# A change to a kernel

A Trainium2 kernel in Tile for eight cores. Each change is traced through the code before it is run; then its result is given, and at the end why.

## The inputs

From the reference program:

~~~python
D_MODEL = 2048
BATCH = 1
SEQ = 256
DEPTH = 2
HEAD_DIM = 128
N_MIX_HEADS = D_MODEL // HEAD_DIM
A_HEADS = 3 * N_MIX_HEADS // 4
A_WIDTH = A_HEADS * HEAD_DIM
B_GROUPS = N_MIX_HEADS - A_HEADS
B_GROUP_DIM = HEAD_DIM
B_WIDTH = B_GROUPS * B_GROUP_DIM
EVEN_IN_WIDTH = 3 * A_WIDTH + B_WIDTH
DILATED_CONFIGS = ((128, 1), (512, 4), (2048, 16))
C_HEADS = D_MODEL // (2 * HEAD_DIM)
C_QK_WIDTH = C_HEADS * 2 * HEAD_DIM
C_V_DIM = 2 * HEAD_DIM
ODD_IN_WIDTH = 2 * C_QK_WIDTH + C_HEADS * C_V_DIM
D_FF = 4 * D_MODEL
NUM_BUCKETS = 32
MAX_DISTANCE = 1024
BIAS_HEADS = A_HEADS + C_HEADS
Q_BLOCK = 128
NORM_EPS = 1e-6
NEG_INF = -1e30
N_EVEN = (DEPTH + 1) // 2
N_ODD = DEPTH // 2
kernel_name = "hybrid_dilated_fourier_diffattn_encoder"
_drawn_inputs = setup_float32
def setup_float32(seed: int = 0) -> dict:
    key = jax.random.key(0)
    ks = jax.random.split(key, 20)
    f32 = jnp.float32
    nrm = lambda k, shape, s: jax.random.normal(k, shape, f32) * s
    return {
        'x': nrm(ks[0], (BATCH, SEQ, D_MODEL), 1.0),
        'norm_mix_g': 1.0 + nrm(ks[1], (DEPTH, D_MODEL), 0.02),
        'norm_ffn_g': 1.0 + nrm(ks[2], (DEPTH, D_MODEL), 0.02),
        'norm_final_g': 1.0 + nrm(ks[3], (D_MODEL,), 0.02),
        'rel_bias_table': nrm(ks[4], (NUM_BUCKETS, BIAS_HEADS), 0.3),
        'w_in_even': nrm(ks[5], (N_EVEN, D_MODEL, EVEN_IN_WIDTH), D_MODEL ** -0.5),
        'w_fnet': nrm(ks[6], (N_EVEN, B_GROUPS, B_GROUP_DIM, B_GROUP_DIM), B_GROUP_DIM ** -0.5),
        'w_out_even': nrm(ks[7], (N_EVEN, D_MODEL, D_MODEL), D_MODEL ** -0.5),
        'w_qkv_odd': nrm(ks[8], (N_ODD, D_MODEL, ODD_IN_WIDTH), D_MODEL ** -0.5),
        'lambda_q1': nrm(ks[9], (N_ODD, HEAD_DIM), 0.1),
        'lambda_k1': nrm(ks[10], (N_ODD, HEAD_DIM), 0.1),
        'lambda_q2': nrm(ks[11], (N_ODD, HEAD_DIM), 0.1),
        'lambda_k2': nrm(ks[12], (N_ODD, HEAD_DIM), 0.1),
        'subln_g': 1.0 + nrm(ks[13], (N_ODD, C_V_DIM), 0.02),
        'w_out_odd': nrm(ks[14], (N_ODD, D_MODEL, D_MODEL), D_MODEL ** -0.5),
        'w_ff1': nrm(ks[15], (DEPTH, D_MODEL, D_FF), D_MODEL ** -0.5),
        'w_ff2': nrm(ks[16], (DEPTH, D_FF, D_MODEL), 0.5 * D_FF ** -0.5),
    }
def setup_float32(seed=0):
    import zlib
    import numpy as np
    out = dict(_drawn_inputs(seed))
    spreads = {}
    factors = {'norm_mix_g': 3.287,
     'norm_ffn_g': 3.589,
     'norm_final_g': 8.68,
     'lambda_q1': 3.092,
     'subln_g': 35.814,
     'lambda_q2': 3.531}
    for name, (base, spread) in spreads.items():
        noise = np.random.default_rng([zlib.crc32(name.encode()), seed]).standard_normal(out[name].shape)
        drawn = base * np.exp(spread * noise) if base else spread * noise
        out[name] = __import__('jax').numpy.asarray(drawn.astype(out[name].dtype))
    for name, factor in factors.items():
        out[name] = (out[name] * factor).astype(out[name].dtype)
    return out
def setup_inputs():
    return {k: jnp.asarray(v).astype(jnp.bfloat16) for k, v in setup_float32(0).items()}
~~~

## The kernel

This version passes the check below. Parts that the changes do not touch are left out, as marked.

~~~python
import math
import ml_dtypes
import numpy as np
import concourse.bass as bass
from concourse import mybir
BF = mybir.dt.bfloat16
F32 = mybir.dt.float32
HF = mybir.dt.float16
AF = mybir.ActivationFunctionType
OP = mybir.AluOpType
AX = mybir.AxisListType.X
D = 2048
EPS = 1e-6
GS = 16.0
FS = 4.0
# ... lines 16 to 19 left out
QSCALE = 1.0 / math.sqrt(128.0)
# ... lines 21 to 27 left out
def _bucket(rel):
    half, exact = 16, 8
    n = np.abs(rel)
    nf = np.maximum(n, 1).astype(np.float32)
    large = exact + (np.log(nf / np.float32(exact)) / np.float32(math.log(1024 / exact)) * np.float32(half - exact)).astype(np.int32)
    large = np.minimum(large, half - 1)
    return np.where(rel > 0, half, 0) + np.where(n < exact, n, large)
def _consts():
# ... lines 36 to 52 left out
    ident = np.eye(128)
    flip = np.eye(128)[::-1]
    big = np.concatenate([ident, cc, sc, cs, sn], axis=1).astype(np.float16)
    idfl = np.concatenate([ident, flip], axis=1).astype(bf)
    hsel = np.zeros((2, 128, 2), np.float32)
    hsel[0, :, 1] = 1.0
    hsel[1, :, 0] = 1.0
    return big, idfl, onehot.astype(bf), np.stack([lnc] * 12 + [0 * lnc] * 8).astype(np.float32), hsel
def kernel(tc, ins, outs):
# ... lines 62 to 67 left out
    hsel_d = nc.inline_tensor(hsel_np, name="hselc")
    x = ins["x"][0]
    w_in = ins["w_in_even"][0]
    w_qkv = ins["w_qkv_odd"][0]
    SYNC = mybir.DependencyInfo(mybir.DependencyClass.Sync, mybir.DependencyReason.DATA)
    from contextlib import ExitStack
    with ExitStack() as es:
# ... lines 75 to 89 stand in the diff
        nc.vector.memset(zer[:], 0.0)
        def mma(out, lhsT, rhs, start, stop):
            nc.tensor.matmul(out, lhsT, rhs, start=start, stop=stop, skip_group_check=True)
        bulk = []
        def bulk_dma(out, in_, depth=4):
            d = nc.sync.dma_start(out=out, in_=in_)
            if len(bulk) >= depth:
                tc.add_manual_dep(d.ins, bulk[-depth].ins.name, SYNC, reason="bulk depth")
            bulk.append(d)
            return d
        xs = A.tile([128, 2, 2048], BF, name="xs", tag="xs")
# ... lines 101 to 106 left out
        idfl = A.tile([128, 256], BF, name="idfl")
        nc.scalar.dma_start(out=idfl[:], in_=idfl_d[:])
        identb = idfl[:, 0:128]
        flip = idfl[:, 128:256]
        rows0 = A.tile([16, 128], BF, name="rows0")
# ... lines 112 to 114 left out
        tab = A.tile([32, 20], BF, name="tab")
        nc.gpsimd.dma_start(out=tab[:], in_=ins["rel_bias_table"][:])
        oneh = A.tile([32, 512], BF, name="oneh")
# ... lines 118 to 120 left out
        wq = [W.tile([128, 8, 256], BF, name=f"wq{i}", tag=f"wq{i}") for i in range(2)]
        wk = W.tile([128, 16, 256], BF, name="wk", tag="wk")
        wv = W.tile([128, 16, 256], BF, name="wv", tag="wv")
# ... lines 124 to 126 left out
        for j in range(4):
            ks = slice(j * 4, j * 4 + 4)
            bulk_dma(wq[j // 2][:, (j % 2) * 4:(j % 2) * 4 + 4, :], w_in_v[:, ks, bass.ds(colq, 256)], 5)
            bulk_dma(wk[:, ks, :], w_in_v[:, ks, bass.ds(col0 + 1536, 256)], 5)
            if j < 2:
                load_x(j + 2)
        for j in range(4):
            ks = slice(j * 4, j * 4 + 4)
            bulk_dma(wv[:, ks, :], w_in_v[:, ks, bass.ds(col0 + 3072, 256)], 4)
        gpid = nc.gpsimd.partition_id()
        gpf = nc.gpsimd.snap((gpid >> 2) & (gpid >> 1))
        big = A.tile([128, 1408], HF, name="big")
        bulk_dma(big[:], big_d[:])
        xo = A.tile([128, 2, 256], BF, name="xo")
        bulk_dma(xo[:], xv[:, :, bass.ds(pid * 256, 256)])
        ident = big[:, 0:128]
        ccos = big[:, 128:256]
        csin = big[:, 256:384]
        onesb = A.tile([128, 1], BF, name="onesb")
        nc.vector.memset(onesb[:], 1.0)
        identf = A.tile([128, 128], F32, name="identf")
        onesf = A.tile([128, 128], F32, name="onesf")
        nc.vector.memset(onesf[:], 1.0)
        warm = bank()
# ... lines 151 to 153 left out
        nc.gpsimd.tensor_copy(identf[:], identb)
        rp0 = bank(BF)
        nc.tensor.transpose(rp0[:, 0:16], rows0[:], idfl[0:16, 0:16])
        nc.vector.tensor_scalar(gm0[:], rp0[:, 0:16], 1.0 / GS, None, op0=OP.mult)
        ssq0 = A.tile([128, 2], F32, name="ssq0")
        ssqp = A.tile([128, 2, 4], F32, name="ssqp")
        xT = A.tile([128, 16, 256], HF, name="xT")
        junk = A.tile([128, 512], BF, name="junk", tag="ojk")
        junk2 = A.tile([128, 512], BF, name="junk2")
        def transpose_x(kq):
            tps = [bank(BF), bank(BF)]
            for k in range(4):
                for t in range(2):
                    kk = kq * 4 + k
                    c0 = (k // 2) * 256 + t * 128
                    nc.tensor.transpose(tps[k % 2][:, c0:c0 + 128], xs[:, t, kk * 128:(kk + 1) * 128], identb)
            for k in range(4):
                kk = kq * 4 + k
                tp = tps[k % 2][:, (k // 2) * 256:(k // 2 + 1) * 256]
                if k % 2 == 0:
                    nc.vector.tensor_scalar(xT[:, kk, :], tp, gm0[:, kk:kk + 1], None, op0=OP.mult)
                else:
                    nc.scalar.activation(xT[:, kk, :], tp, AF.Copy, scale=gm0[:, kk:kk + 1])
        def ssq_x(kq):
# ... lines 178 to 184 stand in the diff
                for c, nm in enumerate("qk"):
                    for k in range(kq * 4, kq * 4 + 4):
                        w = wq[k // 8][:, k % 8, sl * 128:(sl + 1) * 128] if nm == "q" else wk[:, k, sl * 128:(sl + 1) * 128]
                        mma((b1, b2)[sl][:, c * 256:(c + 1) * 256], w, xT[:, k, :], k == 0 and c == 0, k == 15)
        def proj_v(kq):
            for t in range(2):
                for k in range(kq * 4, kq * 4 + 4):
                    nc.tensor.matmul(bv[t][:, 0:256], xT[:, k, t * 128:(t + 1) * 128], wv[:, k, :], start=(k == 0), stop=(k == 15))
        toep = A.tile([128, 3, 384], BF, name="toep")
        epsg = A.tile([128, 1], F32, name="epsg")
        nc.vector.memset(epsg[:], EPS / (GS * GS))
        eps1 = A.tile([128, 1], F32, name="eps1")
        nc.vector.memset(eps1[:], EPS)
        def bias_tables():
            fps = bank()
            nc.tensor.matmul(fps[0:20, :], tab[:], oneh[:], start=True, stop=True)
            fsb = A.tile([20, 512], BF, name="fsb")
            nc.vector.tensor_tensor(fsb[:], fps[0:20, :], lnc[:], op=OP.add)
            fd = DP.tile([20, 512], BF, name="fd")
# ... lines 204 to 206 left out
            nc.gpsimd.dma_start(out=toep[:, 0:2], in_=src)
            fa = fd[bass.ds(gpid + 12, 1), 0:1]
            src = bass.AP(tensor=fa.tensor, offset=fa.offset, ap=[[1, 128], [1, 384]])
            nc.gpsimd.dma_start(out=toep[:, 2], in_=src)
        transpose_x(0)
        ssq_x(0)
# ... lines 213 to 244 stand in the diff
        rows = A.tile([14, 128], BF, name="rows")
        nc.gpsimd.dma_start(out=rows[0:2, :], in_=ins["norm_ffn_g"][0, bass.ds(gpid * 256, 256)].rearrange("(k p) -> k p", p=128))
        nc.gpsimd.dma_start(out=rows[2:4, :], in_=ins["norm_mix_g"][1, bass.ds(gpid * 256, 256)].rearrange("(k p) -> k p", p=128))
        nc.gpsimd.dma_start(out=rows[4:6, :], in_=ins["norm_ffn_g"][1, bass.ds(gpid * 256, 256)].rearrange("(k p) -> k p", p=128))
        nc.gpsimd.dma_start(out=rows[6:8, :], in_=ins["norm_final_g"][bass.ds(gpid * 256, 256)].rearrange("(k p) -> k p", p=128))
        nc.gpsimd.dma_start(out=rows[8:10, :], in_=ins["subln_g"][0].rearrange("(k p) -> k p", p=128))
        for i, nm in enumerate(("lambda_q1", "lambda_q2", "lambda_k1", "lambda_k2")):
            nc.gpsimd.dma_start(out=rows[10 + i:11 + i, :], in_=ins[nm][:])
        hsel = A.tile([128, 2], F32, name="hsel")
        nc.gpsimd.dma_start(out=hsel[:], in_=hsel_d[bass.ds(nc.s_assert_within(gpf, 0, 1), 1), :, :].rearrange("a p c -> p (a c)"))
        gfr = A.tile([128, 256], BF, name="gfr")
        nc.gpsimd.dma_start(out=gfr[:], in_=ins["norm_final_g"][bass.ds(gpid * 256, 256)].partition_broadcast(128))
        proj_qk(3)
        fw = bank()
# ... lines 259 to 261 left out
        wcs = A.tile([128, 512], HF, name="wcs")
        nc.scalar.activation(wcs[:], fw[:], AF.Copy, scale=math.sqrt(128.0) / math.sqrt(256.0 * 128.0))
        xres = A.tile([128, 2, 256], F32, name="xres")
        gc = A.tile([128, 14], F32, name="gc")
        nlam = A.tile([128, 1], F32, name="nlam")
        gsub = A.tile([128, 2], F32, name="gsub")
        def small_consts():
            rp = bank(BF)
            nc.tensor.transpose(rp[:, 0:14], rows[:], idfl[0:14, 0:14])
            nc.vector.tensor_copy(gc[:], rp[:, 0:14])
            nc.vector.tensor_scalar(gc[:, 0:8], gc[:, 0:8], 1.0 / GS, None, op0=OP.mult)
            lp = A.tile([128, 2], F32, name="lp")
            nc.vector.tensor_tensor(lp[:], gc[:, 10:12], gc[:, 12:14], op=OP.mult)
            lps = bank()
            nc.tensor.matmul(lps[:, 0:2], onesf[:], lp[:], start=True, stop=True)
            le = A.tile([128, 2], F32, name="le")
            nc.scalar.activation(le[:], lps[:, 0:2], AF.Exp)
            nc.vector.tensor_tensor(nlam[:], le[:, 1:2], le[:, 0:1], op=OP.subtract)
            nc.vector.tensor_scalar(nlam[:], nlam[:], -LAM_INIT, None, op0=OP.add)
            nc.vector.tensor_scalar(gsub[:], gc[:, 8:10], 1.0 - LAM_INIT, None, op0=OP.mult)
            rb = bank(BF)
            for cb in range(2):
                for t in range(2):
                    nc.tensor.transpose(rb[:, cb * 256 + t * 128:cb * 256 + (t + 1) * 128], xo[:, t, cb * 128:(cb + 1) * 128], identb)
            nc.vector.tensor_copy(xres[:].rearrange("p a b -> p (a b)"), rb[:, 0:512])
        def gather(out, in_, stream):
            with tc.collective(replica_groups=GROUPS, shared_outs=[out], sems=1, stream=stream) as cc:
                inc = cc.remote_dma_broadcast_einops(out, in_, remote_sem=cc.sems[0], repeat="R p f -> S p R f")
                cc.wait_inc(cc.sems[0], inc, acquire=[out])
        def alltoall(out, in_, stream):
            with tc.collective(replica_groups=GROUPS, shared_outs=[out], sems=1, stream=stream) as cc:
                inc = cc.remote_dma_broadcast_einops(out, in_, remote_sem=cc.sems[0], rearrange="R P S F -> S P R F")
                cc.wait_inc(cc.sems[0], inc, acquire=[out])
        def load_wout(name):
            w = W.tile([128, 16, 256], BF, name="wout", tag="wout")
# ... lines 297 to 300 left out
        def load_ff1(l):
            ts = {}
            v = ins["w_ff1"][l].rearrange("(r cb p) c -> cb p r c", cb=2, p=128)
            for cb in range(2):
                for j in range(8):
                    t = W.tile([128, 1024], BF, name=f"f1_{cb}_{j}", tag=f"f1_{cb}_{j}")
# ... lines 307 to 309 left out
        def load_ff2(l):
            ts = []
            v = ins["w_ff2"][l].rearrange("(k p) c -> p k c", p=128)
            for j in range(8):
                t = W.tile([128, 2048], BF, name=f"f2_{j}", tag=f"f2_{j}")
                for hf in range(2):
                    bulk_dma(t[:, hf * 1024:(hf + 1) * 1024], v[:, j, hf * 1024:(hf + 1) * 1024])
                ts.append(t)
            return ts
# ... lines 319 to 620 stand in the diff
            b = bank()
            for r in range(8):
                nc.tensor.matmul(b[:, 0:256], ident, rc[:, r, :], start=(r == 0), stop=(r == 7))
            xf = A.tile([128, 256], F32, name=f"xf{t}", tag=f"xf{t}")
            nc.vector.tensor_tensor(xf[:], b[:, 0:256], xtok[:, t, :], op=OP.add)
            st = A.tile([128, 129], F32, name=f"st{t}")
            fj = A.tile([128, 256], BF, name=f"fj{t}", tag="ojk")
            nc.scalar.activation(fj[:], xf[:], AF.Square, accum_out=st[:, 128:129])
            nc.vector.scalar_tensor_tensor(st[:, 0:128].bitcast(HF), xf[:], 1.0 / GS, gfr[:], op0=OP.mult, op1=OP.mult)
            gf = A.tile([128, 8, 129], F32, name=f"gf{t}", tag=f"gx{t}")
            gather(gf[:], st[:], "ab"[t])
            ss = A.tile([128, 1], F32, name=f"ssf{t}")
            nc.vector.tensor_reduce(ss[:], gf[:, :, 128:129].rearrange("p r o -> p (r o)"), axis=AX, op=OP.add)
            lg = A.tile([128, 1], F32, name=f"lgf{t}")
            nc.scalar.activation(lg[:], ss[:], AF.Ln, scale=1.0 / (D * GS * GS), bias=epsg[:])
            rf = A.tile([128, 1], F32, name=f"rf{t}")
            nc.scalar.activation(rf[:], lg[:], AF.Exp, scale=-0.5)
            for hf in range(2):
# ... lines 639 to 642 stand in the diff
~~~

## The check

Each version is built for the chip and then run in the instruction-level simulator with its race detector on. The run must end, and the outputs must be finite and agree with the reference within bounds. A version can fail by a data race, a semaphore race, a deadlock, NaN or inf, wrong values, a read of memory that it has not written, or a refusal by the build. The simulator fills memory that was never written with NaN and refuses most reads of bytes that still belong to an earlier tile. Tile gives a tile its slot at its first write; tiles of one tag take their slots in the order in which the code first writes them, while other ready work may be reordered; a deadlock over slots is found when the kernel is built.

## Change 1, to the kernel above

~~~diff
--- before.py
+++ after.py
@@ -75,15 +75,16 @@
         es.enter_context(nc.allow_non_contiguous_dma(reason="small loads"))
         W = es.enter_context(tc.sbuf_pool(name="W", bufs=1))
         A = es.enter_context(tc.sbuf_pool(name="A", bufs=1))
-        PP = es.enter_context(tc.psum_pool(name="P", bufs=4))
-        PA = es.enter_context(tc.psum_pool(name="PA", bufs=1))
+        PP = es.enter_context(tc.psum_pool(name="P", bufs=1))
         es.enter_context(tc.manual_schedule(engines={mybir.EngineType.PE}))
         DP = es.enter_context(tc.tile_pool(name="DR", bufs=1, space=bass.MemoryType.DRAM))
+        rot = [0]
+        def bk(i, dt=F32):
+            n = 512 if dt == F32 else 1024
+            return PP.tile([128, n], dt, name="bank", tag=f"b{i}")
         def bank(dt=F32):
-            n = 512 if dt == F32 else 1024
-            return PP.tile([128, n], dt, name="bank", tag="bank")
-        def accs():
-            return [PA.tile([128, 512], F32, name="acc", tag=f"acc{i}") for i in range(4)]
+            rot[0] = (rot[0] + 1) % 4
+            return bk(4 + rot[0], dt)
         head = ExitStack()
         head.enter_context(tc.manual_schedule(engines={mybir.EngineType.DVE, mybir.EngineType.Activation, mybir.EngineType.Pool}))
         zer = A.tile([128, 128], HF, name="zer")
@@ -178,7 +179,7 @@
             cs_ = slice(kq * 512, (kq + 1) * 512)
             nc.scalar.activation(junk[:], xs[:, 0, cs_], AF.Square, accum_out=ssqp[:, 0, kq:kq + 1])
             nc.vector.scalar_tensor_tensor(junk2[:], xs[:, 1, cs_], 1.0, xs[:, 1, cs_], op0=OP.mult, op1=OP.mult, accum_out=ssqp[:, 1, kq:kq + 1])
-        b1, b2, bv0, bv1_ = accs()
+        b1, b2, bv0, bv1_ = [bk(i) for i in range(4)]
         bv = (bv0, bv1_)
         def proj_qk(kq):
             for sl in range(2):
@@ -213,32 +214,31 @@
         transpose_x(1)
         bias_tables()
         ssq_x(1)
+        proj_qk(0)
         transpose_x(2)
         ssq_x(2)
+        proj_qk(1)
         transpose_x(3)
         ssq_x(3)
         nc.vector.tensor_reduce(ssq0[:].rearrange("p (t o) -> p t o", o=1), ssqp[:], axis=AX, op=OP.add)
-        proj_qk(0)
-        proj_qk(1)
-        def rstd_of(ssum, nm):
-            lg = A.tile([128, 2], F32, name="lg" + nm)
+        proj_qk(2)
+        def rstd_of(ssum, nm, n=2):
+            lg = A.tile([128, n], F32, name="lg" + nm)
             nc.scalar.activation(lg[:], ssum, AF.Ln, scale=1.0 / (D * GS * GS), bias=epsg[:])
-            r = A.tile([128, 2], F32, name="r" + nm)
+            r = A.tile([128, n], F32, name="r" + nm)
             nc.scalar.activation(r[:], lg[:], AF.Exp, scale=-0.5)
             return r
-        def rep_of(r, nm):
-            dg = A.tile([128, 2, 128], F32, name="dg" + nm, tag="dg")
-            for t in range(2):
+        def rep_of(r, nm, n=2):
+            dg = A.tile([128, n, 128], F32, name="dg" + nm, tag=f"dg{n}")
+            for t in range(n):
                 nc.vector.tensor_scalar(dg[:, t, :], identb, r[:, t:t + 1], None, op0=OP.mult)
             b = bank()
-            for t in range(2):
-                nc.tensor.matmul(b[:, t * 128:(t + 1) * 128], onesf[:], dg[:, t, :], start=True, stop=True)
-            R = A.tile([128, 256], F32, name="R" + nm, tag="Rrep")
-            nc.vector.tensor_copy(R[:], b[:, 0:256])
+            nc.tensor.matmul(b[:, 0:n * 128], onesf[:], dg[:].rearrange("p t c -> p (t c)"), start=True, stop=True)
+            R = A.tile([128, n * 128], F32, name="R" + nm, tag=f"R{n}" if n == 2 else "R" + nm[-1])
+            nc.vector.tensor_copy(R[:], b[:, 0:n * 128])
             return R
         r0 = rstd_of(ssq0[:], "0")
         R0 = rep_of(r0, "0")
-        proj_qk(2)
         head.close()
         wf = A.tile([128, 2, 128], BF, name="wf")
         nc.gpsimd.dma_start(out=wf[:], in_=ins["w_fnet"][0, bass.ds((gpid & 1) * 2, 2)].rearrange("g p c -> p g c"))
@@ -319,302 +319,291 @@
         wout0 = load_wout("w_out_even")
         ff1_0 = load_ff1(0)
         ff2_0 = load_ff2(0)
-        def logits(hd, qT, kT):
-            S = [bank(), bank()]
-            for t in range(2):
-                nc.tensor.matmul(S[t][:, 0:256], flip, toep[:, hd, 128 - t * 128:384 - t * 128], start=True, stop=False)
-                nc.tensor.matmul(S[t][:, 0:256], qT[:, t * 128:(t + 1) * 128], kT, start=False, stop=True)
-            return S
+        def logits(b, hd, t, q, k):
+            nc.tensor.matmul(b[:, 0:256], flip, toep[:, hd, 128 - t * 128:384 - t * 128], start=True, stop=False)
+            nc.tensor.matmul(b[:, 0:256], q, k, start=False, stop=True)
+            return b
         def softmax(S, nm, mul=None):
-            nm_ = A.tile([128, 2], F32, name="nm" + nm)
-            p = A.tile([128, 2, 256], HF, name="p" + nm)
-            s = A.tile([128, 2], F32, name="s" + nm)
-            rs = A.tile([128, 2], F32, name="rs" + nm)
-            dg = A.tile([128, 2, 128], HF, name="dgs" + nm)
-            for t in range(2):
-                nc.vector.tensor_reduce(nm_[:, t:t + 1], S[t][:, 0:256], axis=AX, op=OP.max, negate=True)
-            for t in range(2):
-                nc.scalar.activation(p[:, t, :], S[t][:, 0:256], AF.Exp, bias=nm_[:, t:t + 1], accum_out=s[:, t:t + 1])
-            for t in range(2):
-                nc.vector.reciprocal(rs[:, t:t + 1], s[:, t:t + 1])
-                if mul is None:
-                    nc.vector.tensor_scalar(dg[:, t, :], identb, rs[:, t:t + 1], None, op0=OP.mult)
-                else:
-                    nc.vector.tensor_scalar(dg[:, t, :], identb, rs[:, t:t + 1], mul, op0=OP.mult, op1=OP.mult)
+            mx = A.tile([128, 1], F32, name="mx" + nm)
+            p = A.tile([128, 256], HF, name="p" + nm)
+            sm = A.tile([128, 1], F32, name="sm" + nm)
+            rs = A.tile([128, 1], F32, name="rs" + nm)
+            dg = A.tile([128, 128], HF, name="sd" + nm)
+            nc.vector.tensor_reduce(mx[:], S[:, 0:256], axis=AX, op=OP.max, negate=True)
+            nc.scalar.activation(p[:], S[:, 0:256], AF.Exp, bias=mx[:], accum_out=sm[:])
+            nc.vector.reciprocal(rs[:], sm[:])
+            if mul is None:
+                nc.vector.tensor_scalar(dg[:], identb, rs[:], None, op0=OP.mult)
+            else:
+                nc.vector.tensor_scalar(dg[:], identb, rs[:], mul, op0=OP.mult, op1=OP.mult)
             return p, dg
-        def transpose_part(bs, p, dg, first=True, last=True):
+        def transpose_into(b, parts):
             for jb in range(2):
-                for t in range(2):
-                    mma(bs[jb][:, t * 128:(t + 1) * 128], p[:, t, jb * 128:(jb + 1) * 128], dg[:, t, :], first and t == 0, last)
-        def evac_pT(bs, nm):
-            pT = A.tile([128, 2, 256], HF, name="pT" + nm)
-            nc.vector.tensor_copy(pT[:, 0, :], bs[0][:, 0:256])
-            nc.scalar.copy(pT[:, 1, :], bs[1][:, 0:256])
-            return pT
-        def transposed(part, nm):
-            bs = [bank(), bank()]
-            transpose_part(bs, *part)
-            return evac_pT(bs, nm)
-        def qk_evac(b, R, nm):
-            q = A.tile([128, 256], HF, name="q" + nm)
-            k = A.tile([128, 256], HF, name="k" + nm)
-            nc.vector.scalar_tensor_tensor(q[:], b[:, 0:256], QSCALE, R[:], op0=OP.mult, op1=OP.mult)
-            nc.vector.tensor_tensor(k[:], b[:, 256:512], R[:], op=OP.mult)
-            return q, k
-        def v_evac(b, r, nm):
-            v = A.tile([128, 2, 256], HF, name="v" + nm)
-            nc.scalar.activation(v[:, 0, :], b[0][:, 0:256], AF.Copy, scale=r[:, 0:1])
-            nc.vector.tensor_scalar(v[:, 1, :], b[1][:, 0:256], r[:, 1:2], None, op0=OP.mult)
-            return v
-        q1, k1 = qk_evac(b1, R0, "a")
-        q2, k2 = qk_evac(b2, R0, "b")
+                for i, (p, dg) in enumerate(parts):
+                    nc.tensor.matmul(b[:, jb * 128:(jb + 1) * 128], p[:, jb * 128:(jb + 1) * 128], dg[:], start=(i == 0), stop=(i == len(parts) - 1))
+        def two(ap):
+            return ap.rearrange("p (a c) -> p a c", a=2)
+        def tok(t):
+            return slice(t * 128, (t + 1) * 128)
+        qs, ks_ = [], []
+        for sl, b in enumerate((b1, b2)):
+            q = A.tile([128, 256], HF, name=f"q0{sl}")
+            k = A.tile([128, 256], HF, name=f"k0{sl}")
+            nc.vector.scalar_tensor_tensor(q[:], b[:, 0:256], QSCALE, R0[:], op0=OP.mult, op1=OP.mult)
+            nc.vector.tensor_tensor(k[:], b[:, 256:512], R0[:], op=OP.mult)
+            qs.append(q)
+            ks_.append(k)
         proj_v(0)
-        S1 = logits(0, q1, k1[:])
-        p1, d1 = softmax(S1, "a")
-        S2 = logits(1, q2, k2[:])
-        p2, d2 = softmax(S2, "b")
+        sms = []
+        for sl in range(2):
+            Ss = [logits(bank(), sl, t, qs[sl][:, tok(t)], ks_[sl][:]) for t in range(2)]
+            sms.append([softmax(Ss[t], f"0{sl}{t}") for t in range(2)])
         proj_v(1)
         proj_v(2)
         fas = []
-        for i, q in enumerate((q1, q2)):
+        for i, q in enumerate(qs):
             fb = bank()
             for t in range(2):
-                nc.tensor.matmul(fb[:, t * 256:(t + 1) * 256], q[:, t * 128:(t + 1) * 128], wcs[:, i * 256:(i + 1) * 256], start=True, stop=True)
+                nc.tensor.matmul(fb[:, t * 256:(t + 1) * 256], q[:, tok(t)], wcs[:, i * 256:(i + 1) * 256], start=True, stop=True)
             fs = A.tile([128, 2, 256], HF, name=f"fas{i}")
             if i == 0:
                 nc.vector.tensor_copy(fs[:].rearrange("p a b -> p (a b)"), fb[:])
             else:
                 nc.scalar.copy(fs[:].rearrange("p a b -> p (a b)"), fb[:])
             fas.append(fs)
-        pT1 = transposed((p1, d1), "a")
-        pT2 = transposed((p2, d2), "b")
-        so = [A.tile([128, 256], HF, name=f"so{i}", tag=f"so{i}") for i in range(2)]
-        go = [A.tile([128, 8, 256], HF, name=f"go{i}", tag=f"go{i}") for i in range(2)]
+        pTs = []
+        for sl in range(2):
+            pT = A.tile([128, 2, 2, 128], HF, name=f"pT0{sl}")
+            for t in range(2):
+                b = bank()
+                transpose_into(b, [sms[sl][t]])
+                if t == 0:
+                    nc.vector.tensor_copy(pT[:, t].rearrange("p a b -> p (a b)"), b[:, 0:256])
+                else:
+                    nc.scalar.copy(pT[:, t].rearrange("p a b -> p (a b)"), b[:, 0:256])
+            pTs.append(pT)
         ob = bank()
         for sl in range(2):
             for i, (t, tr) in enumerate(((0, 0), (0, 1), (1, 0), (1, 1))):
                 off = 384 + tr * 512 + t * 256
                 nc.tensor.matmul(ob[:, sl * 256:(sl + 1) * 256], fas[sl][:, t, tr * 128:(tr + 1) * 128], big[:, off:off + 256], start=(i == 0), stop=(i == 3))
-        obs = A.tile([128, 512], F32, name="obs")
-        nc.vector.tensor_scalar(obs[:], ob[:], hsel[:, 0:1], None, op0=OP.mult)
+        obs = A.tile([128, 2, 2, 128], F32, name="obs")
+        nc.vector.tensor_scalar(obs[:].rearrange("p s t c -> p (s t c)"), ob[:], hsel[:, 0:1], None, op0=OP.mult)
         proj_v(3)
-        v0 = v_evac(bv, r0, "0")
-        for sl, pT in enumerate((pT1, pT2)):
+        v0 = A.tile([128, 2, 256], HF, name="v0")
+        nc.scalar.activation(v0[:, 0, :], bv[0][:, 0:256], AF.Copy, scale=r0[:, 0:1])
+        nc.vector.tensor_scalar(v0[:, 1, :], bv[1][:, 0:256], r0[:, 1:2], None, op0=OP.mult)
+        go = [A.tile([128, 8, 256], HF, name=f"go{i}", tag=f"go{i}") for i in range(2)]
+        for t in range(2):
             o = bank()
-            for jb in range(2):
-                nc.tensor.matmul(o[:, 0:256], v0[:, jb, sl * 128:(sl + 1) * 128], pT[:, jb, :], start=(jb == 0), stop=(jb == 1))
-            nc.vector.scalar_tensor_tensor(so[sl][:], o[:, 0:256], hsel[:, 1:2], obs[:, sl * 256:(sl + 1) * 256], op0=OP.mult, op1=OP.add)
-            gather(go[sl][:], so[sl][:], "ab"[sl])
+            for sl in range(2):
+                for jb in range(2):
+                    nc.tensor.matmul(o[:, tok(sl)], v0[:, jb, tok(sl)], pTs[sl][:, t, jb, :], start=(jb == 0), stop=(jb == 1))
+            so = A.tile([128, 256], HF, name=f"so{t}", tag=f"so{t}")
+            nc.vector.scalar_tensor_tensor(two(so[:]), two(o[:, 0:256]), hsel[:, 1:2], obs[:, :, t, :], op0=OP.mult, op1=OP.add)
+            gather(go[t][:], so[:], "ab"[t])
         small_consts()
         wq1v = w_qkv.rearrange("(r cb p) c -> cb p r c", cb=2, p=128)
         wqkv1 = {}
         def load_qkv1():
-            wqkv1["q"] = W.tile([128, 16, 256], BF, name="w1q", tag="wk")
-            wqkv1["k"] = W.tile([128, 16, 256], BF, name="w1k", tag="wv")
-            wqkv1["v", 0] = W.tile([128, 8, 256], BF, name="w1v0", tag="wq0")
-            wqkv1["v", 1] = W.tile([128, 8, 256], BF, name="w1v1", tag="wq1")
-            for cb in range(2):
-                for s3, nm in enumerate(("q", "k", "v")):
+            wqkv1["k"] = W.tile([128, 16, 256], BF, name="w1k", tag="wk")
+            wqkv1["q", 0] = W.tile([128, 8, 256], BF, name="w1q0", tag="wq0")
+            wqkv1["q", 1] = W.tile([128, 8, 256], BF, name="w1q1", tag="wq1")
+            wqkv1["v"] = W.tile([128, 16, 256], BF, name="w1v", tag="wv")
+            for s3, nm in ((1, "k"), (0, "q"), (2, "v")):
+                for cb in range(2):
                     for jh in range(2):
-                        if nm == "v":
-                            dst = wqkv1["v", cb][:, jh * 4:(jh + 1) * 4, :]
+                        if nm == "q":
+                            dst = wqkv1["q", cb][:, jh * 4:(jh + 1) * 4, :]
                         else:
                             dst = wqkv1[nm][:, cb * 8 + jh * 4:cb * 8 + (jh + 1) * 4, :]
                         bulk_dma(dst, wq1v[cb, :, jh * 4:(jh + 1) * 4, bass.ds(pid * 256 + s3 * 2048, 256)])
+        def wqkv(nm, kt):
+            return wqkv1["q", kt // 8][:, kt % 8, :] if nm == "q" else wqkv1[nm][:, kt, :]
         gx = [A.tile([128, 8, 256], HF, name=f"gx{i}", tag=f"gx{i}") for i in range(2)]
-        def scaled_residual(gcol, nm):
-            xg = A.tile([128, 2, 256], F32, name=f"xg{nm}", tag="xg")
+        def xt(t, kt):
+            return gx[t][:, kt % 8, tok(kt // 8)]
+        xg = A.tile([128, 2, 256], F32, name="xg")
+        def scaled_residual(gcol, t):
             for cb in range(2):
-                nc.vector.tensor_scalar(xg[:, cb, :], xres[:, cb, :], gc[:, gcol + cb:gcol + cb + 1], None, op0=OP.mult)
-            return xg
-        def residual(cb, ps, gcol, nm, xg):
-            g = gc[:, gcol + cb:gcol + cb + 1]
-            sx = A.tile([128, 256], HF, name=f"sx{nm}{cb}", tag=f"sx{cb}")
-            nc.vector.scalar_tensor_tensor(sx[:], ps, g, xg[:, cb, :], op0=OP.mult, op1=OP.add)
-            nc.vector.tensor_tensor(xres[:, cb, :], ps, xres[:, cb, :], op=OP.add)
-            sq = A.tile([128, 256], BF, name=f"sq{nm}{cb}", tag=f"sq{cb}")
-            nc.scalar.activation(sq[:], xres[:, cb, :], AF.Square)
-            return sx, sq
-        def ssq_mm(sqb, cb, sq):
+                nc.vector.tensor_scalar(xg[:, cb, tok(t)], xres[:, cb, tok(t)], gc[:, gcol + cb:gcol + cb + 1], None, op0=OP.mult)
+        def residual(t, b, gcol, ngcol, nm):
+            sx = A.tile([128, 256], HF, name=f"sx{nm}{t}", tag=f"sx{t}")
+            for cb in range(2):
+                nc.vector.scalar_tensor_tensor(sx[:, tok(cb)], b[:, tok(cb)], gc[:, gcol + cb:gcol + cb + 1], xg[:, cb, tok(t)], op0=OP.mult, op1=OP.add)
+            gather(gx[t][:], sx[:], "ab"[t])
+            nc.vector.tensor_tensor(xres[:, :, tok(t)], two(b[:, 0:256]), xres[:, :, tok(t)], op=OP.add)
+            sq = A.tile([128, 2, 128], BF, name=f"sq{nm}{t}", tag=f"sq{t}")
+            nc.scalar.activation(sq[:], xres[:, :, tok(t)], AF.Square)
+            if ngcol is not None:
+                scaled_residual(ngcol, t)
+            return sq
+        def stats(t, sq, nm):
+            b = bank()
+            for cb in range(2):
+                nc.tensor.matmul(b[:, 0:1], sq[:, cb, :], onesb[:], start=(cb == 0), stop=(cb == 1))
+            s1 = A.tile([128, 1], F32, name=f"s1{nm}{t}")
+            nc.vector.tensor_copy(s1[:], b[:, 0:1])
+            g1 = A.tile([128, 8, 1], F32, name=f"g1{nm}{t}")
+            gather(g1[:], s1[:], "cd"[t])
+            ss = A.tile([128, 1], F32, name=f"ss{nm}{t}")
+            nc.vector.tensor_reduce(ss[:], g1[:].rearrange("p r o -> p (r o)"), axis=AX, op=OP.add)
+            return rstd_of(ss[:], f"{nm}{t}", 1)
+        def out_proj(wo, gos, gcol, ngcol, nm):
+            sqs = []
             for t in range(2):
-                nc.tensor.matmul(sqb[:, cb * 2 + t:cb * 2 + t + 1], sq[:, t * 128:(t + 1) * 128], onesb[:], start=True, stop=True)
-        def ssq_gather(sqb, nm):
-            s4 = A.tile([128, 4], F32, name="s4" + nm)
-            nc.vector.tensor_copy(s4[:], sqb[:, 0:4])
-            g4 = A.tile([128, 8, 4], F32, name="g4" + nm)
-            gather(g4[:], s4[:], "s")
-            ss = A.tile([128, 2], F32, name="ss" + nm)
-            nc.vector.tensor_reduce(ss[:].rearrange("p (t o) -> p t o", o=1), g4[:].rearrange("p r (c t) -> p t (r c)", t=2), axis=AX, op=OP.add)
-            return rstd_of(ss[:], nm)
-        def reduce_sum(rc):
-            b = bank()
+                b = bank()
+                for cb in range(2):
+                    for kt in range(16):
+                        nc.tensor.matmul(b[:, tok(cb)], wo[:, kt, tok(cb)], gos[t][:, kt // 2, tok(kt % 2)], start=(kt == 0), stop=(kt == 15))
+                sqs.append(residual(t, b, gcol, ngcol, nm))
+            return sqs
+        def ff1(l, w1, sqs, nm, extra):
+            ffT = A.tile([128, 2, 8, 128], HF, name=f"ffT{l}", tag="ffT")
+            rr = [stats(0, sqs[0], nm), None]
             for t in range(2):
-                for r in range(8):
-                    nc.tensor.matmul(b[:, t * 128:(t + 1) * 128], rc[:, r, t * 128:(t + 1) * 128], ident, start=(r == 0), stop=(r == 7))
-            return b
-        def proj_and_ff1(l, wo, tiles, gcol, w1, nm, between):
-            xg = scaled_residual(gcol, nm)
-            banks = [bank(), bank()]
-            sqs = []
-            n = len(tiles)
-            for cb in range(2):
-                for i, (kt, ap) in enumerate(tiles):
-                    nc.tensor.matmul(banks[cb][:, 0:256], wo[:, kt, cb * 128:(cb + 1) * 128], ap, start=(i == 0), stop=(i == n - 1))
-                sx, sq = residual(cb, banks[cb][:, 0:256], gcol, nm, xg)
-                gather(gx[cb][:], sx[:], "ab"[cb])
-                sqs.append(sq)
-            sqb = bank()
-            for cb in range(2):
-                ssq_mm(sqb, cb, sqs[cb])
-            r = ssq_gather(sqb, nm)
-            fb = accs()
-            for cb in range(2):
-                for m in range(8):
-                    for j in range(8):
-                        mma(fb[m // 2][:, (m % 2) * 256:(m % 2 + 1) * 256], w1[cb, j][:, m * 128:(m + 1) * 128], gx[cb][:, j, :], cb == 0 and j == 0 and m % 2 == 0, cb == 1 and j == 7)
-                    if cb == 0 and m == 7:
-                        between()
-                        R = rep_of(r, "f" + nm)
-            ffT = A.tile([128, 8, 256], HF, name=f"ffT{l}", tag="ffT")
-            for i in range(4):
-                rl = A.tile([128, 512], F32, name=f"rl{l}{i}", tag=f"rl{i % 2}")
-                for z in range(2):
-                    zs = slice(z * 256, (z + 1) * 256)
-                    nc.vector.scalar_tensor_tensor(rl[:, zs], fb[i][:, zs], 0.0, R[:], op0=OP.max, op1=OP.mult)
-                nc.scalar.activation(ffT[:, 2 * i:2 * i + 2, :].rearrange("p a b -> p (a b)"), rl[:], AF.Square, scale=1.0 / FS)
+                fb = [bk(2 * t), bk(2 * t + 1)]
+                for kt in range(16):
+                    for m in range(8):
+                        mma(fb[m // 4][:, tok(m % 4)], w1[kt // 8, kt % 8][:, tok(m)], xt(t, kt), kt == 0 and m % 4 == 0, kt == 15)
+                    if t == 0 and kt == 1:
+                        rr[1] = stats(1, sqs[1], nm)
+                    if t == 0 and kt == 9:
+                        extra()
+                    if kt == 11:
+                        R = rep_of(rr[t], f"{nm}{t}", 1)
+                for i in range(2):
+                    rl = A.tile([128, 4, 128], F32, name=f"rl{l}{t}{i}", tag=f"rl{i}")
+                    nc.vector.scalar_tensor_tensor(rl[:], fb[i][:].rearrange("p (m c) -> p m c", m=4), 0.0, R[:].unsqueeze(1).to_broadcast([128, 4, 128]), op0=OP.max, op1=OP.mult)
+                    nc.scalar.activation(ffT[:, t, 4 * i:4 * i + 4, :], rl[:], AF.Square, scale=1.0 / FS)
             return ffT
-        def ff2_chunk(ffT, w2, t, g, snd, view):
-            b = bank()
-            for ft in range(8):
-                nc.tensor.matmul(b[:], ffT[:, ft, t * 128:(t + 1) * 128], view(w2[ft][:], g), start=(ft == 0), stop=(ft == 7))
-            if g % 2 == 0:
-                nc.scalar.activation(snd, view(b[:], None), AF.Copy, scale=FS * FS)
-            else:
-                nc.vector.tensor_scalar(snd, view(b[:], None), FS * FS, None, op0=OP.mult)
-        def ff2_by_columns(ffT, w2, at_half):
+        def ff2(ffT, w2, part):
             recv = []
-            for cb in range(2):
-                def view(ap, g):
-                    if g is None:
-                        return ap.rearrange("p (r b) -> p r b", r=4)
-                    return ap.rearrange("p (r c b) -> p r c b", r=8, c=2)[:, g * 4:(g + 1) * 4, cb, :]
-                snd = A.tile([128, 8, 256], HF, name=f"snd{cb}", tag=f"snd{cb}")
-                for t in range(2):
-                    for g in range(2):
-                        ff2_chunk(ffT, w2, t, g, snd[:, g * 4:(g + 1) * 4, t * 128:(t + 1) * 128], view)
-                    if cb == 1 and t == 0:
-                        at_half(recv[0])
-                rc = A.tile([128, 8, 256], HF, name=f"rc{cb}", tag=f"rc{cb}")
-                alltoall(rc[:], snd[:], "ab"[cb])
+            for t in range(2):
+                snd = A.tile([128, 8, 256], HF, name=f"snd{t}", tag=f"snd{t}")
+                for g in range(4):
+                    b = bank()
+                    for ft in range(8):
+                        nc.tensor.matmul(b[:], ffT[:, t, ft, :], w2[ft][:, g * 512:(g + 1) * 512], start=(ft == 0), stop=(ft == 7))
+                    dst = snd[:, g * 2:(g + 1) * 2, :].rearrange("p r b -> p (r b)")
+                    if g % 2 == 0:
+                        nc.scalar.activation(dst, b[:], AF.Copy, scale=FS * FS)
+                    else:
+                        nc.vector.tensor_scalar(dst, b[:], FS * FS, None, op0=OP.mult)
+                    if t == 1 and g == 1:
+                        part(0, recv[0])
+                rc = A.tile([128, 8, 256], HF, name=f"rc{t}", tag=f"rc{t}")
+                alltoall(rc[:], snd[:], "ab"[t])
                 recv.append(rc)
             return recv[1]
-        def ff2_by_tokens(ffT, w2, part):
-            recv = []
-            for t in range(2):
-                def view(ap, g):
-                    if g is None:
-                        return ap
-                    return ap[:, g * 512:(g + 1) * 512]
-                snd = A.tile([128, 8, 256], HF, name=f"snt{t}", tag=f"snd{t}")
-                for g in range(4):
-                    ff2_chunk(ffT, w2, t, g, snd[:, g * 2:(g + 1) * 2, :].rearrange("p r b -> p (r b)"), view)
-                    if t == 1 and g == 1:
-                        part(0, recv[0])
-                rc = A.tile([128, 8, 256], HF, name=f"rct{t}", tag=f"rc{t}")
-                alltoall(rc[:], snd[:], "ab"[t])
-                recv.append(rc)
-            part(1, recv[1])
-        tl = [(2 * r + w_, go[w_][:, r, :]) for w_ in range(2) for r in range(8)]
-        keep = {}
-        def half0(rc):
-            keep["xg"] = scaled_residual(2, "b")
-            b = reduce_sum(rc)
-            sx, keep["sq"] = residual(0, b[:, 0:256], 2, "b", keep["xg"])
-            gather(gx[0][:], sx[:], "a")
-        ffT = proj_and_ff1(0, wout0, tl, 0, ff1_0, "a", lambda: None)
-        rc1 = ff2_by_columns(ffT, ff2_0, half0)
+        sqs = out_proj(wout0, go, 0, 2, "a")
+        ffT = ff1(0, ff1_0, sqs, "a", lambda: None)
+        sqb = {}
+        def reduce0(t, rc):
+            b = bank()
+            for cb in range(2):
+                for r in range(8):
+                    nc.tensor.matmul(b[:, tok(cb)], rc[:, r, tok(cb)], ident, start=(r == 0), stop=(r == 7))
+            sqb[t] = residual(t, b, 2, 4, "b")
+        rc1 = ff2(ffT, ff2_0, reduce0)
         load_qkv1()
         wout1 = load_wout("w_out_odd")
         ff1_1 = load_ff1(1)
         ff2_1 = load_ff2(1)
-        bq0, bq1, bva, bvb = accs()
-        bq = (bq0, bq1)
-        bv1 = (bva, bvb)
-        def qk_part(cb, c, which):
-            nm, off = (("q", 0), ("k", 256))[which]
-            for j in range(8):
-                mma(bq[c][:, off:off + 256], wqkv1[nm][:, cb * 8 + j, c * 128:(c + 1) * 128], gx[cb][:, j, :], cb == 0 and j == 0 and which == 0, cb == 1 and j == 7)
-        def v_part(cb, t):
-            for j in range(8):
-                nc.tensor.matmul(bv1[t][:, 0:256], gx[cb][:, j, t * 128:(t + 1) * 128], wqkv1["v", cb][:, j, :], start=(cb == 0 and j == 0), stop=(cb == 1 and j == 7))
-        sqb = bank()
-        ssq_mm(sqb, 0, keep["sq"])
-        qk_part(0, 0, 0)
-        qk_part(0, 0, 1)
-        qk_part(0, 1, 0)
-        b = reduce_sum(rc1)
-        sx, sq = residual(1, b[:, 0:256], 2, "b", keep["xg"])
-        gather(gx[1][:], sx[:], "b")
-        qk_part(0, 1, 1)
-        ssq_mm(sqb, 1, sq)
-        r2_ = ssq_gather(sqb, "b")
-        v_part(0, 0)
-        v_part(0, 1)
-        qk_part(1, 0, 0)
-        qk_part(1, 0, 1)
-        R1 = rep_of(r2_, "b")
-        q, k = qk_evac(bq[0], R1, "10")
-        qk_part(1, 1, 0)
-        S = logits(2, q, k[:])
-        pd0 = softmax(S, "10")
-        qk_part(1, 1, 1)
-        q, k = qk_evac(bq[1], R1, "11")
-        v_part(1, 0)
-        S = logits(2, q, k[:])
-        pd1 = softmax(S, "11", nlam[:])
-        v_part(1, 1)
-        v1 = v_evac(bv1, r2_, "1")
-        ab = [bank(), bank()]
-        transpose_part(ab, *pd0, last=False)
-        transpose_part(ab, *pd1, first=False)
-        aT = evac_pT(ab, "1")
-        ot = [bank(), bank()]
-        for t in range(2):
+        def qk_part(b, c0, nm, sl, t, first):
+            for kt in range(16):
+                mma(b[:, c0:c0 + 128], wqkv(nm, kt)[:, tok(sl)], xt(t, kt), first and kt == 0, kt == 15)
+        def v_part(b, t, half):
+            for kt in range(half * 8, half * 8 + 8):
+                nc.tensor.matmul(b[:, 0:256], xt(t, kt), wqkv("v", kt), start=(kt == 0), stop=(kt == 15))
+        q1 = A.tile([128, 2, 256], HF, name="q1")
+        k1 = A.tile([128, 2, 256], HF, name="k1")
+        v1 = A.tile([128, 2, 256], HF, name="v1")
+        def evac_qk(dst, b, c0, t, R, mul):
+            Rb = R[:].unsqueeze(1).to_broadcast([128, 2, 128])
+            nc.vector.scalar_tensor_tensor(dst[:, :, tok(t)], two(b[:, c0:c0 + 256]), mul, Rb, op0=OP.mult, op1=OP.mult)
+        qk0 = bk(0)
+        qk_part(qk0, 0, "k", 0, 0, True)
+        rr0 = stats(0, sqb[0], "b")
+        qk_part(qk0, 128, "k", 1, 0, False)
+        qk_part(qk0, 256, "q", 0, 0, False)
+        reduce0(1, rc1)
+        qk_part(qk0, 384, "q", 1, 0, False)
+        R = rep_of(rr0, "b0", 1)
+        evac_qk(k1, qk0, 0, 0, R, 1.0)
+        evac_qk(q1, qk0, 256, 0, R, QSCALE)
+        vb0 = bk(1)
+        v_part(vb0, 0, 0)
+        rr1 = stats(1, sqb[1], "b")
+        v_part(vb0, 0, 1)
+        nc.scalar.activation(v1[:, 0, :], vb0[:, 0:256], AF.Copy, scale=rr0[:])
+        kb1 = bk(2)
+        qk_part(kb1, 0, "k", 0, 1, True)
+        qk_part(kb1, 128, "k", 1, 1, False)
+        R = rep_of(rr1, "b1", 1)
+        evac_qk(k1, kb1, 0, 1, R, 1.0)
+        qb1 = bk(3)
+        qk_part(qb1, 0, "q", 0, 1, True)
+        qk_part(qb1, 128, "q", 1, 1, False)
+        evac_qk(q1, qb1, 0, 1, R, QSCALE)
+        sm1 = []
+        Ss = [logits(bank(), 2, 0, q1[:, c, tok(0)], k1[:, c, :]) for c in range(2)]
+        sm1.append([softmax(Ss[c], f"1{c}0", nlam[:] if c else None) for c in range(2)])
+        vb1 = bk(0)
+        v_part(vb1, 1, 0)
+        Ss = [logits(bank(), 2, 1, q1[:, c, tok(1)], k1[:, c, :]) for c in range(2)]
+        sm1.append([softmax(Ss[c], f"1{c}1", nlam[:] if c else None) for c in range(2)])
+        v_part(vb1, 1, 1)
+        nc.scalar.activation(v1[:, 1, :], vb1[:, 0:256], AF.Copy, scale=rr1[:])
+        aT = A.tile([128, 2, 256], HF, name="aT")
+        ot = [None, None]
+        def mix(t):
+            b = bk(1 + t)
+            transpose_into(b, sm1[t])
+            nc.vector.tensor_copy(aT[:, t, :], b[:, 0:256])
+        def values(t):
+            ot[t] = bk((3, 0)[t])
             for jb in range(2):
-                nc.tensor.matmul(ot[t][:, 0:256], aT[:, jb, t * 128:(t + 1) * 128], v1[:, jb, :], start=(jb == 0), stop=(jb == 1))
-        ojk = A.tile([128, 512], BF, name="ojk", tag="ojk")
-        osq = A.tile([128, 2], F32, name="osq")
-        on = A.tile([128, 2, 256], HF, name="on")
-        for t in range(2):
-            nc.scalar.activation(ojk[:, t * 256:(t + 1) * 256], ot[t][:, 0:256], AF.Square, accum_out=osq[:, t:t + 1])
-        for t in (1, 0):
-            nc.vector.tensor_copy(on[:, t, :], ot[t][:, 0:256])
-        olg = A.tile([128, 2], F32, name="olg")
-        nc.scalar.activation(olg[:], osq[:], AF.Ln, scale=1.0 / 256, bias=eps1[:])
-        ors = A.tile([128, 2], F32, name="ors")
-        nc.scalar.activation(ors[:], olg[:], AF.Exp, scale=-0.5)
-        od = A.tile([128, 2, 128], HF, name="od")
-        for t in range(2):
-            nc.vector.tensor_scalar(od[:, t, :], identb, ors[:, t:t + 1], None, op0=OP.mult)
-        so1 = [A.tile([128, 256], HF, name=f"so1{i}", tag=f"so{i}") for i in range(2)]
+                nc.tensor.matmul(ot[t][:, 0:256], aT[:, t, tok(jb)], v1[:, jb, :], start=(jb == 0), stop=(jb == 1))
         go1 = [A.tile([128, 8, 256], HF, name=f"go1{i}", tag=f"go{i}") for i in range(2)]
-        oT = [bank(), bank()]
-        for e in range(2):
-            for t in range(2):
-                nc.tensor.matmul(oT[e][:, t * 128:(t + 1) * 128], on[:, t, e * 128:(e + 1) * 128], od[:, t, :], start=True, stop=True)
-        nc.vector.tensor_scalar(so1[0][:], oT[0][:, 0:256], gsub[:, 0:1], None, op0=OP.mult)
-        nc.scalar.activation(so1[1][:], oT[1][:, 0:256], AF.Copy, scale=gsub[:, 1:2])
-        for e in range(2):
-            gather(go1[e][:], so1[e][:], "ab"[e])
-        tl = [(2 * r + e, go1[e][:, r, :]) for e in range(2) for r in range(8)]
+        def sub_norm(t):
+            oj = A.tile([128, 256], BF, name=f"oj{t}", tag="ojk")
+            osq = A.tile([128, 1], F32, name=f"osq{t}")
+            nc.scalar.activation(oj[:], ot[t][:, 0:256], AF.Square, accum_out=osq[:])
+            lg = A.tile([128, 1], F32, name=f"olg{t}")
+            nc.scalar.activation(lg[:], osq[:], AF.Ln, scale=1.0 / 256, bias=eps1[:])
+            ors = A.tile([128, 1], F32, name=f"ors{t}")
+            nc.scalar.activation(ors[:], lg[:], AF.Exp, scale=-0.5)
+            on = A.tile([128, 256], HF, name=f"on{t}")
+            nc.vector.tensor_copy(on[:], ot[t][:, 0:256])
+            od = A.tile([128, 128], HF, name=f"od{t}")
+            nc.vector.tensor_scalar(od[:], identb, ors[:], None, op0=OP.mult)
+            return on, od
+        def send_o(t, on, od):
+            b = bk(1 + t)
+            for e in range(2):
+                nc.tensor.matmul(b[:, tok(e)], on[:, tok(e)], od[:], start=True, stop=True)
+            so = A.tile([128, 256], HF, name=f"so1{t}", tag=f"so{t}")
+            for e in range(2):
+                nc.vector.tensor_scalar(so[:, tok(e)], b[:, tok(e)], gsub[:, e:e + 1], None, op0=OP.mult)
+            gather(go1[t][:], so[:], "ab"[t])
+        mix(0)
+        values(0)
+        mix(1)
+        n0 = sub_norm(0)
+        values(1)
+        n1 = sub_norm(1)
+        send_o(0, *n0)
+        send_o(1, *n1)
+        sqs = out_proj(wout1, go1, 4, None, "c")
         xtok = A.tile([128, 2, 256], F32, name="xtok")
         def token_major_residual():
             for t in range(2):
                 b = bank()
                 for cb in range(2):
-                    nc.tensor.matmul(b[:, cb * 128:(cb + 1) * 128], xres[:, cb, t * 128:(t + 1) * 128], identf[:], start=True, stop=True)
+                    nc.tensor.matmul(b[:, tok(cb)], xres[:, cb, tok(t)], identf[:], start=True, stop=True)
                 nc.scalar.copy(xtok[:, t, :], b[:, 0:256])
-        ffT = proj_and_ff1(1, wout1, tl, 4, ff1_1, "c", token_major_residual)
+        ffT = ff1(1, ff1_1, sqs, "c", token_major_residual)
         fin = A.tile([128, 2, 2048], BF, name="fin", tag="xs")
         out = outs[0][0]
         def final_part(t, rc):
@@ -639,4 +628,4 @@
                 cs_ = slice(hf * 1024, (hf + 1) * 1024)
                 nc.vector.tensor_scalar(fin[:, t, cs_].rearrange("p (r c) -> p r c", r=4), gf[:, hf * 4:(hf + 1) * 4, 0:128].bitcast(HF), rf[:], None, op0=OP.mult)
                 nc.sync.dma_start(out=out[t * 128:(t + 1) * 128, cs_], in_=fin[:, t, cs_])
-        ff2_by_tokens(ffT, ff2_1, final_part)
+        final_part(1, ff2(ffT, ff2_1, final_part))
~~~

### Trace

**Step 1. The diff, hunk by hunk.**
- Hunk 1: the PSUM pools become one pool with `bufs=1`. `bk(i)` uses tag `b{i}`, and `bank()` rotates over b4 to b7; `accs()` goes.
- Hunk 2: `b1, b2, bv0, bv1_` become `bk(0)` to `bk(3)`.
- Hunk 3: `proj_qk(0..2)` move between the x transposes. `rstd_of` and `rep_of` take `n`, with tags `dg{n}`, `R2`, `R0`, `R1`; one matmul replaces two.
- Hunk 4: layers are split by token half t instead of column half cb. It touches `logits`, `softmax`, `pT`, `obs`, `so`, `go`, the `wk`/`wq0`/`wq1`/`wv` reuse, `gx`, `xg`, `residual`, `stats` on streams "c"/"d", `ff1`, `ff2`, layer 1 and `xtok`.
- Hunk 5: the last call becomes `final_part(1, ff2(...))`.

**Step 2. PSUM space and rotation.** Eight tags at one slot each, 512 F32 or 1024 BF, make 2 KiB apiece: 8 banks, the whole PSUM per partition. Can the PE, in program order, need a slot whose reader sits behind a later PE instruction? First trips: `warm` is b5, `rp0` b6, `transpose_x(0)` takes b7 and b4, `transpose_x(1)` takes b5 and b6, `fps` takes b7. Each earlier reader (`gm0`, the `xT` evacuations) is written before the reuse and needs no later PE work. Middle: each `sl` takes two logits banks, read by `softmax` alone; then two `fb`, four `pT`, `ob` and two `o` follow, each evacuated by DVE or ACT at once. Lines 151 to 153, which use `warm`, are left out. No cycle appears in the printed lines.

**Step 3. Fixed banks.** Layer 0 holds b0 to b3 until the q/k evacuation and `v0`. `ff1` then uses `bk(0), bk(1)` for t=0 and `bk(2), bk(3)` for t=1. In layer 1 `qk0`=b0, `vb0`=b1, `kb1`=b2, `qb1`=b3, `vb1`=b0 after `evac_qk(q1, qk0, ...)`, `mix` uses b1 and b2, `values` b3 and b0, `send_o` b1 and b2. Each predecessor's last reader is written earlier and depends only on earlier matmuls. This closes.

**Step 4. Accumulation flags.** The Trainium skill's PSUM page says a starting matmul clears the written-bits of the whole bank in the quadrants it writes. Does an interleaved group lose its sum? In `ff1`, `kt == 0 and m % 4 == 0` starts at m=0 on fb[0] and m=4 on fb[1]; m=1..3 and 5..7 find clear bits and overwrite, then kt=1..15 add. In `qk0` only the first part passes `first=True`; the later three overwrite at kt=0 in their own columns. In `transpose_into`, jb=0 is complete before jb=1 starts, and `out_proj` and `reduce0` finish cb=0 before cb=1. The sums survive.

**Step 5. Layer 0 layouts.** `transpose_into` puts columns jb*128 as [key, query of half t], so `pT[:, t, jb, :]` matches `v0[:, jb, tok(sl)]`. `o` is [d, sl*128 + token], and `obs[:, :, t, :]` is [128, 2, 128] to match `two(o[:, 0:256])`. After the gather, `gos[t][:, kt // 2, tok(kt % 2)]` pairs with weight row block kt = 2r + sl, as the old `2 * r + w_` did. `hsel` and `r0` are written earlier. The shapes agree.

**Step 6. Weight and gx indexing.** `wq1v` is (cb, p, r, c), so kt = cb*8 + r. `xt(t, kt)` takes rank kt % 8 and columns `tok(kt // 8)`, the cb half of `sx`. `wqkv("q", kt)` picks tile kt // 8. At kt=0, 9 and 15 the pairs are (cb 0, r 0), (1, 1) and (1, 7) on both sides. They line up.

**Step 7. New operands of `residual`.** First call, from `out_proj(wout0, go, 0, 2, "a")` with t=0: `scalar_tensor_tensor(sx[:, tok(cb)], b[:, tok(cb)], gc[:, gcol + cb:...], xg[:, cb, tok(t)], ...)`. Writers: `b` by the 32 matmuls above it; `gc` by `small_consts()`, called before; `xg` by what?

The tile is made by `xg = A.tile([128, 2, 256], F32, name="xg")`, which writes nothing. The only line that writes it is in `scaled_residual`: `nc.vector.tensor_scalar(xg[:, cb, tok(t)], xres[:, cb, tok(t)], ...)`. The removed `proj_and_ff1` began with `xg = scaled_residual(gcol, nm)`, so the old first use had its producer.

**Step 8. Does another call fill it first?** The name `scaled_residual` now occurs in its `def` and in one call: `if ngcol is not None: scaled_residual(ngcol, t)`, at the end of `residual`. Trace by hand:
- out_proj "a", t=0: reads `xg[:, 0, 0:128]`, then `xg[:, 1, 0:128]`; afterwards writes both with column 2.
- t=1: reads `xg[:, 0, 128:256]`, also unwritten; afterwards writes it.
- `reduce0(0, ...)`, gcol 2: reads what t=0 wrote with ngcol 2, which is right.
- out_proj "c", gcol 4: reads what `reduce0` wrote with ngcol 4, which is right.

So only the first pair lacks a producer; a `scaled_residual(0, t)` for both halves is absent. Could an omitted line hold it? Lines 297 to 300 and 307 to 309 stand before `xg` is created, and the hunk prints everything from its creation to the call, so no. Could reordering put the later write first? It follows the read in the code and would be ordered after it; it also depends on the updated `xres`.

**Step 9. What the read meets.** Tile gives a tile its slot at its first write, and here the first access is a read. Either the read is refused as one without a writer, or it takes NaN-filled or foreign bytes. NaN would go into `sx`, through `gather` to all eight cores and on into `ff1`. The read is the earlier event in each case.

**Step 10. Remaining places.** `stats` sends [128, 1] F32 into [128, 8, 1]; whether streams "c" and "d" have a limit the Trainium skill does not say. `R[:].unsqueeze(1).to_broadcast([128, 4, 128])` is a read with step 0, and each `scalar_tensor_tensor` has just one PSUM input. `R`'s tag gives `R0` or `R1` by `nm[-1]`, and each `R` is written before its evacuations. `final_part(1, ...)` gets `recv[1]`. Nothing here comes ahead of step 7.

**Step 11. Weighing.** The uninitialised `xg` in layer 0's residual is met on every schedule and every core. NaN in the outputs would be its consequence, and a builder refusal is only another form of reporting the same read. The forecast is a failure as a read of memory that was never written.

Verdict before the run: it reads memory that it has not written, or goes out of bounds (chance of passing: 3 in 100).

### Result

The version read memory that it had not written, or went out of bounds.

~~~text
concourse.bass_interp.WorkerFailure: Worker process crashed during simulation: 1 (exit code 1), 2 (exit code 1), 3 (exit code 1), 4 (exit code 1), 5 (exit code 1), 6 (exit code 1), 7 (exit code 1), 8 (exit code 1)
Worker 1 raised RuntimeError: Attempt to read data for sbuf tensor xg_660 (id: 108) accessed memory that's uninitialized
(The other workers' errors are in this exception's `raised`, and on stderr.)
~~~

## Trying a fix

Steps 7 and 8 found it: the message's xg_660 is the tile `xg`, and the first `residual` reads it in `out_proj(wout0, go, 0, 2, "a")`. Both token halves need `scaled_residual(0, t)` first; `gc` and `xres` are ready there, and no other call lacks its writer.

~~~diff
--- before.py
+++ after.py
@@ -497,4 +497,6 @@
                 recv.append(rc)
             return recv[1]
+        for t in range(2):
+            scaled_residual(0, t)
         sqs = out_proj(wout0, go, 0, 2, "a")
         ffT = ff1(0, ff1_0, sqs, "a", lambda: None)
~~~

The two calls fill all 2 x 256 columns of `xg` with gain columns 0 and 1 before the first read; later refills follow their half's reads. They add four Vector writes, no tile and no PSUM bank. The remaining risk is a fault that the early stop hid, such as in the gathers of `stats` on streams "c" and "d" or in layer 1. The traced layouts and flags agree, so a pass is likely. Chance of passing: 80 in 100.

The patched version passed the check.

The pass confirms that the missing fill was the fault, and that the gathers on streams "c" and "d" and layer 1, left as risks in the forecast, hold in this check. The patched version was not run on a chip. The patch cures the fault: both halves of `xg` now get the values that the first `residual` needs. It gives up no part of the change, and the printed lines show no other place to mend.

## Why change 1 failed

The rule is in the check: for most reads, this one included, bytes must have a writer of their own tile first, and Tile supplies none for a tile that was only made. Before the change `xg = scaled_residual(gcol, nm)` at the head of `proj_and_ff1`, and the like call in `half0`, filled the tile ahead of each use. On a chip the stale SBUF bytes would be added into `sx` and gathered by every core, so the harm is real, though not run there.

The trace in hindsight. The forecast was right, and by the real cause. Steps 7 and 8 decided it, and both rest on printed lines. Step 1 is false in "`proj_qk(0..2)` move between the x transposes": `proj_qk(0)` and `proj_qk(1)` do, while `proj_qk(2)` follows `transpose_x(3)` and `ssq_x(3)`. Step 8 is loose in "writes both with column 2": `gcol + cb` takes `gc` column 2 for cb 0 and column 3 for cb 1, which does not touch the finding. Step 9 left open how the read would be met; the result settles it as a refused read in the simulator. Step 2 left lines 151 to 153 unseen, and step 10 left streams "c" and "d" open; the patched version keeps both and passed the check.

To carry over. When a change turns a prologue that fills a buffer before each use into a step that fills it for the next use, check who fills it for the first use, for each part of the buffer that is read.
